# A change to a kernel

A Trainium2 kernel in raw Bass. Each change is traced through the code before it is run; then its result is given, and at the end why.

## The inputs

From the reference program:

~~~python
D_MODEL = 1024
BATCH = 1
SEQ = 512
DEPTH = 1
HEAD_DIM = 64
NSA_HEADS = 8
NSA_KV_HEADS = 2
NSA_GROUP = NSA_HEADS // NSA_KV_HEADS
SB_HEADS = 8
CMP_LEN = 32
CMP_STRIDE = 16
CMP_HIDDEN = 256
SEL_LEN = 64
SEL_TOPK = 4
WINDOW = 512
Q_BLOCK = 128
N_BUCKETS = 32
MAX_DISTANCE = 128
D_FF = 4 * D_MODEL
EPS = 1e-6
NEG = -1e30
FORCE_BONUS = 1e4
NSA_Q_W = NSA_HEADS * HEAD_DIM
NSA_KV_W = NSA_KV_HEADS * HEAD_DIM
SB_W = SB_HEADS * HEAD_DIM
SPLITS = (NSA_Q_W, 6 * NSA_KV_W, 3 * NSA_HEADS, 3 * SB_W, 2 * D_MODEL)
IN_COLS = sum(SPLITS)
kernel_name = 'hybrid_nsa_stickbreaking_block'
_drawn_inputs = setup_inputs
def setup_inputs(seed: int = 0) -> dict:
    key = jax.random.key(seed)
    ks = jax.random.split(key, 20)
    def nrm(k, shape, scale):
        return jax.random.normal(k, shape, jnp.float32) * scale
    flat_in = CMP_LEN * HEAD_DIM
    return {
        'x': nrm(ks[0], (BATCH, SEQ, D_MODEL), 1.0),
        'norm_attn': 1.0 + nrm(ks[1], (DEPTH, D_MODEL), 0.1),
        'w_in': nrm(ks[2], (DEPTH, D_MODEL, IN_COLS), D_MODEL ** -0.5),
        'rel_bias': nrm(ks[3], (N_BUCKETS, NSA_HEADS), 0.5),
        'cmp_k_pe': nrm(ks[4], (DEPTH, CMP_LEN, HEAD_DIM), 0.1),
        'cmp_k_w1': nrm(ks[5], (DEPTH, flat_in, CMP_HIDDEN), flat_in ** -0.5),
        'cmp_k_b1': nrm(ks[6], (DEPTH, CMP_HIDDEN), 0.02),
        'cmp_k_w2': nrm(ks[7], (DEPTH, CMP_HIDDEN, HEAD_DIM), CMP_HIDDEN ** -0.5),
        'cmp_v_pe': nrm(ks[8], (DEPTH, CMP_LEN, HEAD_DIM), 0.1),
        'cmp_v_w1': nrm(ks[9], (DEPTH, flat_in, CMP_HIDDEN), flat_in ** -0.5),
        'cmp_v_b1': nrm(ks[10], (DEPTH, CMP_HIDDEN), 0.02),
        'cmp_v_w2': nrm(ks[11], (DEPTH, CMP_HIDDEN, HEAD_DIM), CMP_HIDDEN ** -0.5),
        'w_up_nsa': nrm(ks[12], (DEPTH, NSA_Q_W, D_MODEL), NSA_Q_W ** -0.5),
        'w_up_sb': nrm(ks[13], (DEPTH, SB_W, D_MODEL), SB_W ** -0.5),
        'w_out': nrm(ks[14], (DEPTH, D_MODEL, D_MODEL), D_MODEL ** -0.5),
        'norm_mlp': 1.0 + nrm(ks[15], (DEPTH, D_MODEL), 0.1),
        'w_ff1': nrm(ks[16], (DEPTH, D_MODEL, D_FF), D_MODEL ** -0.5),
        'w_ff2': nrm(ks[17], (DEPTH, D_FF, D_MODEL), D_FF ** -0.5),
        'norm_final': 1.0 + nrm(ks[18], (D_MODEL,), 0.1),
    }
def setup_inputs(seed=0):
    import zlib
    import numpy as np
    out = dict(_drawn_inputs(seed))
    spreads = {}
    factors = {'cmp_k_pe': 24.838, 'cmp_k_b1': 64.0, 'cmp_v_pe': 3.828, 'cmp_v_b1': 8.0}
    for name, (base, spread) in spreads.items():
        noise = np.random.default_rng([zlib.crc32(name.encode()), seed]).standard_normal(out[name].shape)
        drawn = base * np.exp(spread * noise) if base else spread * noise
        out[name] = __import__('jax').numpy.asarray(drawn.astype(out[name].dtype))
    for name, factor in factors.items():
        out[name] = (out[name] * factor).astype(out[name].dtype)
    return out
~~~

## The kernel

This version passes the check below. Parts that the changes do not touch are left out, as marked.

~~~python
import math
from contextlib import ExitStack
import numpy as np
import concourse.bass as bass
from concourse import mybir
F32 = mybir.dt.float32
F32R = mybir.dt.float32r
BF16 = mybir.dt.bfloat16
U32 = mybir.dt.uint32
ALU = mybir.AluOpType
ACT = mybir.ActivationFunctionType
AX = mybir.AxisListType
P = 128
T = 512
D = 1024
KT = D // P
RT = T // P
DH = 64
H = 8
G = 2
HG = H // G
PAIRS = 4
CL, CS = 32, 16
NC = (T - CL) // CS + 1
CM = 256
CI = CL * DH // P
NB = T // 64
TOPK = 4
BUCKETS = 32
FT = 4 * D // P
QF = 4
EPS = 1e-6
ALL = slice(0, P)
GROUP = [slice(0, DH), slice(DH, P)]
HALF = [slice(0, T // 2), slice(T // 2, T)]
BIG = 1e30
FORCE = 1e4
P_CK, P_CV, P_V, P_KS, P_KW, P_QN = 0, 1, 2, 4, 5, 6
P_SV, P_SQK, P_GM = 10, 14, 22
P_UP = P_GM + 16
P_OUT = P_UP + 8
P_FF = P_OUT + 8
FF_ORDER = [(1, 0), (1, 1), (2, 0), (1, 2), (2, 1), (1, 3), (2, 2), (2, 3)]
NPANEL = P_FF + 8 * len(FF_ORDER)
RING = 4
GM_IN_ATT = 12
GM_SB = 4
UNITS = PAIRS * 2 * G * RT
SB_BEFORE = [24, 8] + [12] * 6
SB_BEHIND = [12, 4] + [0] * 6
NS_PRODUCTS = [0, 0, 24] + [3, 1, 3, 3, 3, 1, 3, 3, 3, 1, 2, 3, 3, 1, 3, 3, 3, 1, 2, 3] * 3 + [0]
CMP_TRANSPOSE = [0, 2, 5, 7]
def bank_plan():
    order = [(("pan", 0), 0), (("pan", 1), 1), (("v", 0), 2), ("rms", 5), (("v", 1), 3), ("vec0", 6), ("vec1", 7),
             ("rcol", 4), ("gn", 7), (("pan", 4), 0), ("gnT", 3), (("pan", 5), 1), ("dt", 6),
             ("hid", 5), (("pan", 6), 0), (("pan", 7), 1), ("hidT", 6),
             (("pan", 8), 0), ("kcvc", 7), (("pan", 9), 1)]
    sv = [(("sv", i), 2 + i % 2) for i in range(4)]
    cs = [(("cs", r), 4 + r % 2) for r in range(RT)]
    ct = [(("ct", r), 7 - r % 2) for r in range(RT)]
    order += [sv[0], sv[1], cs[0], sv[2], sv[3], cs[1]]
    for i in range(8):
        order.append((("pan", P_SQK + i), i % 2 + (4 if i >= 6 else 0)))
        if i in CMP_TRANSPOSE:
            order.append(ct[CMP_TRANSPOSE.index(i)])
        if i in (1, 3):
            order.append(cs[2 + i // 2])
    order += [(("z", h, i), 3 * (h % 2) + i) for h in range(H) for i in range(3)]
    order += [(("osb", p), 6) for p in range(PAIRS)]
    order += [(("gm", i), 6 if i > GM_SB and i % 2 == 0 else 7) for i in range(16)]
    order += [(("s", u), u % 3) for u in range(UNITS)]
    order += [(("t", u), 3 + u % 2) for u in range(UNITS)]
    order += [(("ons", p), 5) for p in range(PAIRS)]
    for n in range(KT):
        order += [(("up0", n), 2 * (n % 2)), (("up1", n), 2 * (n % 2) + 1)]
    order += [(("out", n), 4 + n % 2) for n in range(KT)]
    order += [("rms2", 6)]
    for s, (which, q) in enumerate(FF_ORDER):
        order += [(("ff", s, n), n % 4 if which == 1 else 4 + n % 2) for n in range(8 if s < 7 else 4)]
    order += [(("end", t, n), 4 * t + n) for t in range(2) for n in range(4)]
    order += [(("rms3", t), t) for t in range(2)]
    seen, use = {}, {}
    for name, b in order:
        assert name not in use, name
        use[name] = (b, seen.get(b, 0))
        seen[b] = seen.get(b, 0) + 1
    return use
USE = bank_plan()
# ... lines 89 to 102 left out
def later_use(name, i):
    b, use = USE[name]
    bi, per_i = USE[name[:-1] + (name[-1] + RING,)]
    assert b == bi
    return [b, use + (per_i - use) * i]
def ff_use(stage, n, q, i):
    b, use = USE[("ff", stage, n)]
    bq, per_q = USE[("ff", stage + 2, n)]
    bi, per_i = USE[("ff", stage, n + RING)]
    assert b == bq == bi
    return [b, use + (per_q - use) * q + (per_i - use) * i]
def unit(u):
    run, r = divmod(u, RT)
    p, bg = divmod(run, 2 * G)
    return p, bg // G, bg % G, r, run
def block_kernel(nc, xT, panels, w_gn, norms, rel_bias, pe, w1, b1, w2, onehot, cst, outT):
    with ExitStack() as ctx:
        top = [nc.sbuf_base + (-nc.sbuf_base) % 64]
        fence = ctx.enter_context(nc.sbuf_tensor("arena", [P, (nc.sbuf_usable_end - top[0] - 256) // 4], F32))
        limit = nc.sbuf_usable_end
        def place(name, shape, dt=F32, at=None):
            size = int(np.prod(shape[1:])) * (2 if dt == BF16 else 4)
            size += (-size) % 64
            start = top[0] if at is None else at
            if at is None:
                top[0] += size
            assert start + size <= limit, (name, start + size - limit)
            return nc.alloc_sbuf_tensor_at(name, shape, dt, offset=start)
        def sem(name):
            return ctx.enter_context(nc.semaphore(name))
# ... lines 133 to 153 left out
        at_sbk = top[0]
        sk = [place(f"sk{i}", [P, PAIRS, T], F32R) for i in range(2)]
        at_sbv = top[0]
        sv = place("sv", [P, RT, H * DH])
        nv = place("nv", [P, RT, 2, P])
        at_g = top[0]
# ... lines 160 to 177 left out
        vc = place("vc", [P, G, DH])
        maskT = place("maskT", [P, 2, P], F32R)
        nmin = place("nmin", [P, 4])
        rsum = place("rsum", [P, 4])
        rec = place("rec", [P, 4])
        at_pct = top[0]
        pct = place("pct", [P, G, T])
        sq_lo = [sq_l, place("sq_l_odd", [P, PAIRS, T], F32R)]
        ckv = place("ckv", [P, 2, T], at=at_pct)
        xs = place("xs", [P, KT, T], at=at_gm)
        x2 = [place(f"x2{i}", [P, G, T], at=at_gm + 4096 * i) for i in range(2)]
        bm = [place(f"bm{i}", [P, CI, G * 32], at=at_gm + 8192 + 4096 * i) for i in range(2)]
        oneh = place("oneh", [BUCKETS + 1, 2 * T], at=at_gm + 16384)
        vec = place("vec", [H, 2 * T], at=at_gm + 20480)
# ... lines 192 to 221 left out
        kd1 = place("kd1", [P, 2, T], F32R, at=tmp_at)
        sq_odd[1] = place("sq_odd1", [P, T], F32R, at=tmp_at)
        KOFF = [0, T, 2 * T, T + 3 * P]
        KLEN = [T - P * k for k in range(RT)]
        SBW = 2 * T + 2 * P
        behind_gm = at_gm + 2048 * GM_SB
        ew = [place(f"ew{i}", [P, SBW], at=at_g + 5120 * i) for i in range(2)]
        sp_h = [place(f"sp_h{i}", [P, SBW], F32R, at=(at_g + 10240, behind_gm)[i]) for i in range(2)]
        sp_l = [place(f"sp_l{i}", [P, SBW], F32R, at=behind_gm + 5120 * (i + 1)) for i in range(2)]
        ns = [place(f"ns{i}", [P, T], at=at_sbk + 2048 * i) for i in range(4)]
        pt = [place(f"pt{i}", [P, RT, T], at=at_sbk + 8192 + 8192 * i) for i in range(2)]
        gm2 = place("gm2", [P, 16 - GM_IN_ATT, T], at=at_g)
        mx = [place(f"mx{i}", [P, T], at=at_sbk + 16384 + 2048 * i) for i in range(4)]
        x_res = place("x_res", [P, KT, T], at=at_sbk)
        h2h = place("h2h", [P, KT, T], F32R, at=at_q)
        h2l = place("h2l", [P, KT, T], F32R, at=at_q + 16384)
        r_h = place("r_h", [P, 2 * 8, T], F32R, at=at_sbv)
# ... lines 239 to 241 left out
        bank = [ctx.enter_context(nc.psum_tensor(f"bank{i}", [P, T], F32)) for i in range(8)]
        full = [sem(f"bank{i}_full") for i in range(8)]
        free = [sem(f"bank{i}_free") for i in range(8)]
        def where(name):
            return name if isinstance(name, list) else USE[name]
        def claim(eng, name):
            b, n = where(name)
            if not (isinstance(n, int) and n == 0):
                eng.wait_ge(free[b], n)
            return bank[b]
        def filled(ins, name):
            ins.then_inc(full[where(name)[0]], 1)
        def result(eng, name):
            b, n = where(name)
            eng.wait_ge(full[b], n + 1)
            return bank[b]
        def emptied(ins, name):
            ins.then_inc(free[where(name)[0]], 1)
        def stored(eng, name):
            b, n = where(name)
            eng.wait_ge(free[b], n + 1)
        x_in = [sem(f"x_in{i}") for i in range(KT)]
        small_in, table_in, cst_in, gn_in, cmp_in = sem("norms_in"), sem("bias_table_in"), sem("constants_in"), sem("gate_weights_in"), sem("cmp_weights_in")
# ... lines 265 to 272 left out
        rst, gn_split, gate_st = sem("rstd_ready"), sem("gate_weights_split"), sem("branch_gate_steps")
        t_in, t_hi = sem("scaled_in_bank"), sem("scaled_hi")
        bm_done, hid_act, kc_cp, kc_split = sem("block_matrices"), sem("hidden_gelu"), sem("kc_copied"), sem("kc_split")
        c_bias, c_min, c_sub, c_exp, c_pready, c_link = sem("cmp_bias"), sem("cmp_min"), sem("cmp_less_min"), sem("cmp_exp"), sem("cmp_probs"), sem("cmp_links")
        q_twice, k_twice = sem("stick_queries_twice"), sem("keys_twice")
        zc, ze, zl, zs = sem("z_clamped"), sem("z_exp"), sem("z_log"), sem("softplus")
        zh, zlo, c_acc, pv_sb = sem("softplus_hi"), sem("softplus_lo"), sem("stick_sums"), sem("stick_pv_first_half")
        o_hi = sem("mixer_out_hi")
        s_exp, s_rec, s_nrm, s_pv = sem("scores_exp"), sem("sum_reciprocal"), sem("probs_ready"), sem("sparse_pv")
        sig_done, mxs, m_hi, m_lo = sem("gates"), sem("mixed"), sem("mixed_hi"), sem("mixed_lo")
        x_sq, x_ss, h2hi, h2lo, rs2 = sem("x_squared"), sem("x_sqsum"), sem("h2_hi"), sem("h2_lo"), sem("rstd2_ready")
        r_pos, r_sc, r_hi, r_lo = sem("relu"), sem("relu_squared"), sem("r_hi"), sem("r_lo")
        y_sq, y_ss, rs3, y_fin = sem("y_squared"), sem("y_sqsum"), sem("rstd3_ready"), sem("y_final")
        vf = nc.dram_tensor("bias_by_distance", [H, 2 * T], F32, kind="Internal").ap()
        def gate_tile(i):
            return gm[:, i, :] if i < GM_IN_ATT else gm2[:, i - GM_IN_ATT, :]
        SB_A = [(0, 0, T), (1, T, 2 * T), (2, 2 * T, SBW)]
        def stick_pv_done(eng, h):
            if h % 2:
                result(eng, ("osb", h // 2))
            else:
                eng.wait_ge(pv_sb, h // 2 + 1)
        def sparse_pv_done(eng, run):
            p, bg = divmod(run, 2 * G)
            if bg == 2 * G - 1:
                result(eng, ("ons", p))
            else:
                eng.wait_ge(s_pv, (2 * G - 1) * p + bg + 1)
        block = ctx.enter_context(nc.Block())
        @block.sync
        def _(sp):
            def panel(p, i=0):
                if p >= RING:
                    sp.wait_ge(w_used, p - RING + 1 + RING * i)
                sp.dma_start(wraw[p % RING][:], panels[p + RING * i].rearrange("p (k m) -> p k m", k=8)).then_inc(w_in[p % RING], 16)
            def panel_loop(first, last):
                rounds = (last - first) // RING
                with sp.Fori(0, rounds) as i:
                    for j in range(RING):
                        panel(first + j, i)
                for p in range(first + RING * rounds, last):
                    panel(p)
            for k in range(KT):
                if k < 2:
                    sp.dma_start(wraw[0][:, 4 * k:4 * k + 4], panels[0].rearrange("p (k m) -> p k m", k=8)[:, 4 * k:4 * k + 4]).then_inc([first_in, w_in[0]][k], 16)
                sp.dma_start(xs[:, k, :], xT[:, k, :]).then_inc(x_in[k], 16)
                if k == 3:
                    panel(1)
            panel(2)
            panel(3)
            sp.dma_start(relx[0:BUCKETS, :], rel_bias).then_inc(table_in, 16)
            sp.dma_start(oneh[:], onehot).then_inc(table_in, 16)
            sp.dma_start(ident[:], cst[:, 2 * P + 2 * T:3 * P + 2 * T]).then_inc(table_in, 16)
            sp.dma_start(gns[:], w_gn).then_inc(gn_in, 16)
            sp.dma_start(pes[:], pe).then_inc(cmp_in, 16)
            sp.dma_start(b1s[:], b1).then_inc(cmp_in, 16)
            sp.dma_start(w2k[:, :, 0, :], w2[0]).then_inc(cmp_in, 16)
            sp.dma_start(w2k[:, :, 1, :], w2[0]).then_inc(cmp_in, 16)
            sp.dma_start(w2v[:], w2[1]).then_inc(cmp_in, 16)
            panel(RING)
            panel(RING + 1)
            for i in range(2):
                sp.dma_start(w1s[i][:], w1[i]).then_inc(cmp_in, 16)
            sp.dma_start(cstb[:], cst[:, 0:2 * P + 2 * T]).then_inc(cst_in, 16)
            sp.dma_start(tables[:], cst[:, 3 * P + 2 * T:]).then_inc(cst_in, 16)
            panel_loop(RING + 2, P_GM + GM_SB + 4)
            for q in range(PAIRS):
                stick_pv_done(sp, H - 1 if q else H - 2)
                sp.dma_start(hank[:, q], bass.AP(vf.tensor, 3 * P + 2 * T * q, [[1, P], [HG * 2 * T, G], [1, T]])).then_inc(hank_in[q], 16)
            panel_loop(P_GM + GM_SB + 4, P_UP)
            sparse_pv_done(sp, 4 * PAIRS - 1)
            panel_loop(P_UP, P_UP + RING)
            for n in range(RING):
                sp.dma_start(x_res[:, 2 * n:2 * n + 2], xT[:, 2 * n:2 * n + 2, :]).then_inc(xres_in, 16)
                panel(P_UP + RING + n)
            panel_loop(P_UP + 2 * RING, NPANEL)
            for t in range(2):
                for n in range(KT):
                    sp.wait_ge(y_fin, KT * t + n + 1)
                    sp.dma_start(outT[:, n, HALF[t]], x_res[:, n, HALF[t]]).then_inc(out_sem, 16)
            sp.wait_ge(out_sem, 16 * 2 * KT)
        @block.gpsimd
        def _(pool):
            def low(p, i=0):
                s = p % RING
                pool.wait_ge(w_hi, p + 1 + RING * i)
                nc.gpsimd.tensor_tensor(wlo[:, s], wraw[s][:], whi[:, s].bitcast(F32), ALU.subtract).then_inc(w_lo, 1)
            for got, done, half in ((first_hi, first_lo, slice(0, 4)), (w_hi, w_lo, slice(4, 8))):
                pool.wait_ge(got, 1)
                nc.gpsimd.tensor_tensor(wlo[:, 0, half], wraw[0][:, half], whi[:, 0, half].bitcast(F32), ALU.subtract).then_inc(done, 1)
            rounds = (NPANEL - 1) // RING
            with pool.Fori(0, rounds) as i:
                for p in range(1, RING + 1):
                    low(p, i)
            for p in range(RING * rounds + 1, NPANEL):
                low(p)
        @block.scalar
        def _(act):
            A = nc.scalar.activation
            def exp_and_ln():
                nc.scalar.preload_act_table_set("natural_log_exp_and_others")
            exp_and_ln()
            act.dma_start(nrm[:], norms).then_inc(small_in, 16)
            def split(p):
                s = p % RING
                act.wait_ge(w_in[s], 16 * (p // RING + 1))
                if p >= RING:
                    result(act, panel_product(p - RING))
                A(whi[:, s], wraw[s][:], ACT.Copy).then_inc(w_hi, 1)
            def split_half(p, half):
                s = p % RING
                if half == 0:
                    act.wait_ge(w_in[s], 16 * (p // RING + 1))
                    result(act, panel_product(p - RING))
                ins = A(whi[:, s, 4 * half:4 * half + 4], wraw[s][:, 4 * half:4 * half + 4], ACT.Copy)
                if half == 1:
                    ins.then_inc(w_hi, 1)
            def split_next(stage, n, q, i):
                p = P_FF + 8 * stage + n + RING
                s = p % RING
                act.wait_ge(w_in[s], 16 * (p // RING + 1) + 16 * (4 * q + i))
                result(act, ff_use(stage, n, q, i))
                A(whi[:, s], wraw[s][:], ACT.Copy).then_inc(w_hi, 1)
# ... lines 396 to 426 left out
            def round_tmp(p, *parts):
                act.wait_ge(t_in, nt[0] + 1)
                b = bank[USE[("pan", p)][0]]
                for a, dst in parts:
                    ins = A(dst, b[a, :], ACT.Copy)
                ins.then_inc(t_hi, 1)
                nt[0] += 1
            def cmp_exp(r):
                act.wait_ge(c_sub, r + 1)
                A(c_p[:, r % 2, :, 0:NC], c_t[:], ACT.Exp, scale=-1.0).then_inc(c_exp, 1)
            for i in range(2):
                stored(act, ("pan", i))
# ... lines 439 to 465 left out
            def queries_twice(p):
                for o in range(2):
                    A(sq_odd[p % 2][GROUP[o]], sq_h[GROUP[1], p], ACT.Copy).then_inc(q_twice, 1)
                act.wait_ge(q_twice, 3 * p + 2)
                A(sq_h[GROUP[1], p], sq_h[GROUP[0], p], ACT.Copy).then_inc(q_twice, 1)
# ... lines 471 to 480 left out
                if i in (1, 3):
                    cmp_exp(2 + i // 2)
            def stick_weights(h):
                act.wait_ge(c_acc, h + 1)
                act.wait_ge(zlo, 3 * h + 3)
                for i, lo, hi in SB_A:
                    emptied(A(ew[h % 2][:, lo:hi], bank[3 * (h % 2) + i][:, 0:hi - lo], ACT.Exp), ("z", h, i))
            def stick_out_high(p):
                A(sq_h[:, p], result(act, ("osb", p))[:], ACT.Copy).then_inc(o_hi, 1)
            for h in range(H):
                w = ew[h % 2]
                if h % 2 == 1 and h >= 3:
                    stick_out_high((h - 3) // 2)
                for i, lo, hi in SB_A:
                    act.wait_ge(zc, 3 * h + i + 1)
                    A(w[:, lo:hi], w[:, lo:hi], ACT.Exp).then_inc(ze, 1)
                for i, lo, hi in SB_A:
                    act.wait_ge(ze, 3 * h + i + 1)
                    A(w[:, lo:hi], w[:, lo:hi], ACT.Ln, bias=onec[:], scale=1.0).then_inc(zl, 1)
                if h:
                    stick_weights(h - 1)
                for i, lo, hi in SB_A:
                    act.wait_ge(zs, 3 * h + i + 1)
                    A(sp_h[h % 2][:, lo:hi], w[:, lo:hi], ACT.Copy).then_inc(zh, 1)
                if h % 2 == 0 and h // 2 + 1 < PAIRS:
                    stored(act, ("pan", P_SQK + 7))
# ... lines 507 to 516 left out
            for i in range(UNITS + 5):
# ... lines 518 to 524 left out
                if i >= 9 and i % 10 in (9, 1) and i < UNITS:
                    split_half(P_GM + GM_SB + RING + (i - 9) // 10, i % 10 % 9)
                u = i - 3
                if 0 <= u < UNITS:
                    r, run = unit(u)[3:]
                    ps = result(act, ("t", u))
                    if run >= 2 and r == 0:
                        sparse_pv_done(act, run - 2)
                    emptied(A(pt[run % 2][:, 0:r + 1, P * r:P * r + P],
                              ps[:, 0:P * (r + 1)].rearrange("p (k t) -> p k t", k=r + 1), ACT.Copy), ("t", u))
                if i >= 16 and i % 16 == 4:
                    p = i // 16 - 1
                    A(qn[0][:, p], result(act, ("ons", p))[:], ACT.Copy).then_inc(o_hi, 1)
            for i in range(16):
                j = i // 2 + 8 * (i % 2)
# ... lines 540 to 560 left out
            stored(act, "rms2")
            A(rstd_b[:], rstd_b[:], ACT.Exp, scale=-1.0).then_inc(rs2, 1)
            def hidden_high(n, nr, row):
                act.wait_ge(r_sc, nr + 1)
                A(r_h[:, row], tmp[:, n % 2], ACT.Copy).then_inc(r_hi, 1)
# ... lines 566 to 598 left out
        def _(dve):
            V = nc.vector
# ... lines 601 to 632 left out
            def values(name, i, dst, width):
                ps = result(dve, name)
                for a in range(2):
                    r = 2 * i + a
                    ins = V.tensor_scalar(dst[r], ps[:, width * a:width * a + width], rcol[:, r:r + 1], None, ALU.mult)
                emptied(ins, name)
# ... lines 639 to 663 left out
            def evac(name, scale, *parts):
                i = nt[0]
                nt[0] += 1
                ps = result(dve, name)
                V.scalar_tensor_tensor(out=ps[:], in0=ps[:], scalar=scale, in1=rstd_b[:],
                                       op0=ALU.mult, op1=ALU.mult).then_inc(t_in, 1)
                dve.wait_ge(t_in, i + 1)
                dve.wait_ge(t_hi, i + 1)
                for a, lo, hi in parts:
                    ins = V.tensor_tensor(lo, ps[a, :], hi.bitcast(F32), ALU.subtract)
                emptied(ins, name)
            def evac_queries(j):
                evac(("pan", P_QN + j), -DH ** -0.5, *((GROUP[g], qn[g][GROUP[1 - g], j], qn[g][GROUP[g], j]) for g in range(G)))
# ... lines 677 to 702 left out
            def cmp_scores(r):
                dview = dmat[:, :, 30 + 8 * r - NC + 1:30 + 8 * r + 1][:, :, ::-1]
                if r:
                    dve.wait_ge(c_exp, r)
                ps = result(dve, ("cs", r))[:].rearrange("p (h a c) -> p h a c", h=H, a=2)
                V.tensor_tensor(c_t[:], ps[:, :, 0, 0:NC], dview, ALU.add).then_inc(c_bias, 1)
                dve.wait_ge(c_bias, r + 1)
                emptied(V.tensor_tensor(c_t[:], ps[:, :, 1, 0:NC], c_t[:], ALU.add), ("cs", r))
                stored(dve, ("cs", r))
                V.tensor_reduce(c_m[:, 0, :], c_t[:], AX.X, ALU.min).then_inc(c_min, 1)
                dve.wait_ge(c_min, r + 1)
                V.tensor_tensor(c_t[:], c_t[:], c_m[:, 0, :].unsqueeze(2).to_broadcast([P, H, NC]), ALU.subtract).then_inc(c_sub, 1)
            sel = [0]
            def step(ins):
                sel[0] += 1
                ins.then_inc(c_link, 1)
                dve.wait_ge(c_link, sel[0])
# ... lines 720 to 747 left out
            def ct_read(r):
                ps = result(dve, ("ct", r))
                ins = V.tensor_copy(pct[:, :, P * r:P * r + P], ps[:, 0:2 * P].rearrange("p (g t) -> p g t", g=G))
                if r >= 2:
                    ins = V.tensor_copy(maskT[0:2 * NB, r - 2, :], ps[0:2 * NB, 2 * P:3 * P])
                emptied(ins, ("ct", r))
# ... lines 754 to 756 left out
            def sb_values(i):
                values(("sv", i), i % 2, [sv[:, r, 2 * P * (i // 2):2 * P * (i // 2) + 2 * P] for r in range(RT)], 2 * P)
# ... lines 759 to 781 left out
            def gate_logit(i):
                if i == GM_SB:
                    stick_pv_done(dve, H - 1)
                emptied(V.tensor_tensor(gate_tile(i), result(dve, ("gm", i))[:], rstd_b[:], ALU.mult), ("gm", i))
            def o_low(name, hi, lo, n):
                ps = result(dve, name)
                dve.wait_ge(o_hi, n + 1)
                emptied(V.tensor_tensor(lo, ps[:], hi.bitcast(F32), ALU.subtract), name)
            for h in range(H):
                w, b = ew[h % 2], 3 * (h % 2)
                if h >= 2:
                    stick_pv_done(dve, h - 2)
                for i, lo, hi in SB_A:
                    result(dve, ("z", h, i))
                    V.tensor_scalar(w[:, lo:hi], bank[b + i][:, 0:hi - lo], 40.0, None, ALU.min).then_inc(zc, 1)
                if h % 2 == 1 and h >= 3:
                    o_low(("osb", (h - 3) // 2), sq_h[:, (h - 3) // 2], sq_l[:, (h - 3) // 2], (h - 3) // 2)
                if h % 2 == 0 and h:
                    gate_logit(h // 2)
                for i, lo, hi in SB_A:
                    dve.wait_ge(zl, 3 * h + i + 1)
                    V.tensor_tensor(w[:, lo:hi], bank[b + i][:, 0:hi - lo], w[:, lo:hi], ALU.max).then_inc(zs, 1)
                if h == 0:
                    gate_logit(0)
                for i, lo, hi in SB_A:
                    dve.wait_ge(zh, 3 * h + i + 1)
                    V.tensor_tensor(sp_l[h % 2][:, lo:hi], w[:, lo:hi], sp_h[h % 2][:, lo:hi].bitcast(F32), ALU.subtract).then_inc(zlo, 1)
            gate_logit(GM_SB)
            o_low(("osb", PAIRS - 1), sq_h[:, PAIRS - 1], sq_l[:, PAIRS - 1], PAIRS - 1)
            for i in range(UNITS + 5):
                if i < UNITS:
                    p, br, g, r, run = unit(i)
                    n = P * (r + 1)
# ... lines 815 to 822 left out
                if 0 <= u < UNITS:
# ... lines 824 to 828 left out
                    V.tensor_scalar(ns[u % 4][:, 0:n], ns[u % 4][:, 0:n], rec[:, u % 4:u % 4 + 1],
                                    gate[:, r, g * HG + p, 2 - br:3 - br], ALU.mult, ALU.mult).then_inc(s_nrm, 1)
                if i % 10 == 3:
                    gate_logit(GM_SB + 1 + i // 10)
# ... lines 833 to 837 left out
            for n in range(KT):
# ... lines 839 to 849 left out
                dve.wait_ge(m_hi, n + 1)
                V.tensor_tensor(hl[:, n], a[:], hh[:, n].bitcast(F32), ALU.subtract).then_inc(m_lo, 1)
            dve.wait_ge(xres_in, 16 * RING)
            def add_sq(n, sq, acc, got, done):
                dve.wait_ge(got, n + 1)
                if n == 0:
                    V.tensor_copy(acc, sq).then_inc(done, 1)
                else:
                    dve.wait_ge(done, n)
                    V.tensor_tensor(acc, acc, sq, ALU.add).then_inc(done, 1)
            for n in range(KT):
# ... lines 861 to 865 left out
                V.scalar_tensor_tensor(out=h2l[:, n], in0=x_res[:, n], scalar=nrm[:, 1, n:n + 1], in1=h2h[:, n].bitcast(F32),
                                       op0=ALU.mult, op1=ALU.subtract).then_inc(h2lo, 1)
            dve.wait_ge(rs2, 1)
            def hidden_tile(name, n, nr, row, peeled=False):
                t = tmp[:, n % 2]
                ps = result(dve, name)
                if not (peeled and n < 2):
                    dve.wait_ge(r_lo, nr - 1)
                V.tensor_scalar(t, ps[:], 0.0, None, ALU.max).then_inc(r_pos, 1)
                dve.wait_ge(r_pos, nr + 1)
                emptied(V.tensor_tensor(t, ps[:], t, ALU.mult), name)
                stored(dve, name)
                V.tensor_tensor(t, t, rstd_b[:], ALU.mult).then_inc(r_sc, 1)
                dve.wait_ge(r_hi, nr + 1)
                V.tensor_tensor(r_l[:, row], t, r_h[:, row].bitcast(F32), ALU.subtract).then_inc(r_lo, 1)
            def add_product(name, n):
                ps = result(dve, name)
                emptied(V.tensor_tensor(x_res[:, n], ps[:], x_res[:, n], ALU.add), name)
# ... lines 884 to 895 left out
            def final_norm(t):
                c = HALF[t]
                dve.wait_ge(rs3, t + 1)
                for n in range(KT):
                    V.scalar_tensor_tensor(out=x_res[:, n, c], in0=x_res[:, n, c], scalar=nrm[:, 2, n:n + 1], in1=tmp[:, 0, c],
                                           op0=ALU.mult, op1=ALU.mult).then_inc(y_fin, 1)
# ... lines 902 to 911 left out
        def _(pe_):
            M = nc.tensor.matmul
            def three(out, lh, ll, rh, rl, start, stop, **kw):
                M(out, ll, rh, start=start, stop=False, **kw)
                M(out, lh, rl, start=False, stop=False, **kw)
                return M(out, lh, rh, start=False, stop=stop, **kw)
# ... lines 918 to 1017 left out
            def cmp_scores(r):
                pe_.wait_ge(kc_split, 2)
                stored(pe_, ("pan", P_QN + 3))
                b = claim(pe_, ("cs", r))
                for h in range(H):
                    g, j = divmod(h, HG)
                    ins = M(b[:, 64 * h:64 * h + 64], qn[g][:, j, P * r:P * r + P], kc[:, g].rearrange("p a c -> p (a c)"),
                            start=True, stop=True)
                filled(ins, ("cs", r))
            def cmp_transpose(r):
                b = claim(pe_, ("ct", r))
                pe_.wait_ge(c_pready, [1, 2, 4, 6][r])
                for g in range(G):
                    ins = nc.tensor.transpose(b[:, P * g:P * g + P], c_g[:, r % 2, HG * g:HG * g + HG, :].rearrange("p j c -> p (j c)"), ident[:])
                if r >= 2:
                    ins = nc.tensor.transpose(b[0:2 * NB, 2 * P:3 * P], c_k[:].rearrange("p g n -> p (g n)"), ident[:])
                filled(ins, ("ct", r))
# ... lines 1035 to 1044 left out
            def gate_products(first, count):
                while count:
                    i, m = divmod(first, 24)
                    n = min(count, 24 - m)
                    panel(P_GM + i, ("gm", i), hh, hl, m, m + n)
                    first, count = first + n, count - n
            def logits(h):
                p, odd = divmod(h, 2)
                keys = sk[odd]
                queries = sq_odd[p % 2][:] if odd else sq_h[:, p]
                b = 3 * odd
                for i in range(3):
                    claim(pe_, ("z", h, i))
                stored(pe_, ("pan", P_SQK + 2 * p + 1))
                pe_.wait_ge(q_twice, 3 * p + 3)
                for k in (0, 1, 3, 2):
                    o = bank[b + KOFF[k] // T][:, KOFF[k] % T:KOFF[k] % T + KLEN[k]]
                    kk = slice(P * k, P * k + P)
                    M(o, keys[:, p, kk], queries[:, P * k:T], start=(k != 3), stop=False, skip_group_check=True)
                    M(o, keys[:, p, kk], sq_lo[odd][:, p, P * k:T], start=False, stop=False, skip_group_check=True)
                    ins = M(o[:, 0:P], ident_r[:], diag_r[:], start=False, stop=False, skip_group_check=True)
                    if k != 1:
                        filled(ins, ("z", h, KOFF[k] // T))
            def stick_sums(h):
                b = 3 * (h % 2)
                pe_.wait_ge(zlo, 3 * h + 3)
                for k in range(RT):
                    for j in range(k, RT):
                        c = KOFF[k] % T + P * (j - k)
                        o = bank[b + KOFF[k] // T][:, c:c + KLEN[j]]
                        w = negtri if j == k else negones
                        for part in (sp_l, sp_h):
                            ins = M(o, w[:], part[h % 2][:, KOFF[j]:KOFF[j] + KLEN[j]], start=False, stop=False, skip_group_check=True)
                ins.then_inc(c_acc, 1)
            def stick_pv(h):
                p, half = divmod(h, 2)
                for i in range(3):
                    stored(pe_, ("z", h, i))
                if half == 0:
                    claim(pe_, ("osb", p))
                o = bank[USE[("osb", p)][0]]
                for k in range(RT):
                    ins = M(o[64 * half:64 * half + 64, P * k:T], sv[:, k, DH * h:DH * h + DH],
                            ew[h % 2][:, KOFF[k]:KOFF[k] + KLEN[k]], start=(k == 0), stop=(k == RT - 1), skip_group_check=True)
                if half == 1:
                    filled(ins, ("osb", p))
                else:
                    ins.then_inc(pv_sb, 1)
            pe_.wait_ge(cast_done, 5)
            pe_.wait_ge(zero_done, 5)
            stored(pe_, ("sv", 2))
            stored(pe_, ("sv", 3))
            logits(0)
            gate_done = 0
            for h in range(H):
                gate_products(gate_done, SB_BEFORE[h])
                gate_done += SB_BEFORE[h]
                if h + 1 < H:
                    logits(h + 1)
                if h:
                    stick_pv(h - 1)
                gate_products(gate_done, SB_BEHIND[h])
                gate_done += SB_BEHIND[h]
                stick_sums(h)
            def scores(u):
                p, br, g, r, run = unit(u)
                n = P * (r + 1)
                b = bank[USE[("s", u)][0]]
                claim(pe_, ("s", u))
                masked = br == 1 and r >= 2
                M(b[:, 0:n], qn[g][:, p, P * r:P * r + P], (kn_h, kd1)[g][:, br, 0:n], start=True, stop=False)
                ins = M(b[:, 0:n], qn[g][:, p, P * r:P * r + P], kn_l[g][:, br, 0:n], start=False, stop=not masked)
                if masked:
                    stored(pe_, ("ct", r))
                    ins = M(b[:, 0:n], maskT[:, r - 2, :], blk_r[:, g, 0:n], start=False, stop=True)
                filled(ins, ("s", u))
            pe_.wait_ge(k_twice, 3)
            scores(0)
            scores(1)
            stick_pv(H - 1)
            def turn(u):
                p, br, g, r, run = unit(u)
                b = bank[USE[("t", u)][0]]
                claim(pe_, ("t", u))
                pe_.wait_ge(s_nrm, u + 1)
                for k in range(r + 1):
                    ins = nc.tensor.transpose(b[:, P * k:P * k + P], ns[u % 4][:, P * k:P * k + P], ident[:])
                filled(ins, ("t", u))
            def sparse_pv(run):
                p, bg = divmod(run, 2 * G)
                br, g = divmod(bg, G)
                o = bank[USE[("ons", p)][0]]
                if bg == 0:
                    claim(pe_, ("ons", p))
                    stored(pe_, ("ct", RT - 2))
                    stored(pe_, ("ct", RT - 1))
                    for gg in range(G):
                        a = slice(32 * p, 32 * p + 32)
                        M(o[64 * gg:64 * gg + 64, :], vc[a, gg, :], pct[a, gg, :], start=True, stop=False, skip_group_check=True)
                stored(pe_, ("t", RT * run + RT - 2))
                stored(pe_, ("t", RT * run + RT - 1))
                for k in range(RT):
                    ins = M(o[64 * g:64 * g + 64, P * k:T], nv[:, k, 1 - br, 64 * g:64 * g + 64], pt[run % 2][:, k, P * k:T],
                            start=False, stop=(k == RT - 1), skip_group_check=True)
                if bg == 2 * G - 1:
                    filled(ins, ("ons", p))
                else:
                    ins.then_inc(s_pv, 1)
            for i in range(UNITS + 5):
                if i < UNITS:
                    if i > 1:
                        scores(i)
                    gate_products(gate_done, NS_PRODUCTS[i])
                    gate_done += NS_PRODUCTS[i]
                if 0 <= i - 2 < UNITS:
                    turn(i - 2)
                u = i - 4
                if 0 <= u < UNITS and u % 4 == 3:
                    sparse_pv(u // 4)
            gate_products(24 * GM_IN_ATT, 24 * (16 - GM_IN_ATT))
            stored(pe_, ("osb", PAIRS - 1))
            stored(pe_, ("ons", PAIRS - 1))
            with pe_.Fori(0, KT // RING) as i:
                for n in range(RING):
                    p = P_UP + n
# ... lines 1170 to 1202 left out
            def total(t):
                b = claim(pe_, ("rms3", t))
                pe_.wait_ge(y_ss, 8 + 4 * t)
                filled(M(b[:, HALF[t]], ones[:], fin_ss[:, HALF[t]], start=True, stop=True), ("rms3", t))
# ... lines 1207 to 1212 left out
def bucket(n):
    exact = BUCKETS // 2
    if n < exact:
        return n
    return min(BUCKETS - 1, exact + int(math.log(n / exact) / math.log(128 / exact) * (BUCKETS - exact)))
# ... lines 1218 to 1241 left out
def kernel(**inputs):
# ... lines 1243 to 1248 left out
    def cols(m):
        n = m.shape[1] // P
        return m.reshape(KT, P, n, P).transpose(2, 1, 0, 3).reshape(n, P, KT * P)
    def kvc(i):
        return w_in[:, kv + P * i:kv + P * i + P]
# ... lines 1254 to 1281 left out
    args = [nc.dram_tensor(k, v.shape, mybir.dt.from_np(v.dtype), kind="ExternalInput").ap() for k, v in arrays.items()]
    args.append(nc.dram_tensor("out_0_dram", (P, KT, T), F32, kind="ExternalOutput").ap())
# ... lines 1284 to 1288 left out
~~~

## The check

Each version is built for the chip and then run in the instruction-level simulator with its race detector on. The run must end, and the outputs must be finite and agree with the reference within bounds. A version can fail by a data race, a semaphore race, a deadlock, NaN or inf, wrong values, a read of memory that it has not written, or a refusal by the build. The simulator fills memory that was never written with NaN and refuses most reads of bytes that still belong to an earlier tile. The race detector takes semaphore waits and drains, with what follows from them, as order. Queue order serves between TensorE's matmuls and transposes, except in the row-tile case below; on another engine it does not order a compute instruction's write after an earlier compute instruction's read, whatever the distance. It also counts as data races, when nothing orders them, two engines on one PSUM bank and 32-partition quadrant, reads included; two matmuls from different row tiles of one tiling mode into one bank and quadrant; and two Pool instructions in which different Q7 cores both read or both write the same 16 partitions, the cores being counted from each operand's start partition. A wait on an engine's compute instruction covers its earlier compute instructions. Most reads of SBUF or PSUM bytes last written under another tensor's name are refused, padding included.

## Change 1, to the kernel above

~~~diff
--- before.py
+++ after.py
@@ -48,7 +48,7 @@
 UNITS = PAIRS * 2 * G * RT
 SB_BEFORE = [24, 8] + [12] * 6
 SB_BEHIND = [12, 4] + [0] * 6
-NS_PRODUCTS = [0, 0, 24] + [3, 1, 3, 3, 3, 1, 3, 3, 3, 1, 2, 3, 3, 1, 3, 3, 3, 1, 2, 3] * 3 + [0]
+NS_PRODUCTS = [0, 0, 24] + ([1, 3, 2, 3, 2, 3, 2, 3] * 8)[:58] + [4, 3, 0]
 CMP_TRANSPOSE = [0, 2, 5, 7]
 def bank_plan():
     order = [(("pan", 0), 0), (("pan", 1), 1), (("v", 0), 2), ("rms", 5), (("v", 1), 3), ("vec0", 6), ("vec1", 7),
@@ -182,6 +182,7 @@
         rec = place("rec", [P, 4])
         at_pct = top[0]
         pct = place("pct", [P, G, T])
+        at_odd = top[0]
         sq_lo = [sq_l, place("sq_l_odd", [P, PAIRS, T], F32R)]
         ckv = place("ckv", [P, 2, T], at=at_pct)
         xs = place("xs", [P, KT, T], at=at_gm)
@@ -225,11 +226,22 @@
         KLEN = [T - P * k for k in range(RT)]
         SBW = 2 * T + 2 * P
         behind_gm = at_gm + 2048 * GM_SB
-        ew = [place(f"ew{i}", [P, SBW], at=at_g + 5120 * i) for i in range(2)]
-        sp_h = [place(f"sp_h{i}", [P, SBW], F32R, at=(at_g + 10240, behind_gm)[i]) for i in range(2)]
-        sp_l = [place(f"sp_l{i}", [P, SBW], F32R, at=behind_gm + 5120 * (i + 1)) for i in range(2)]
-        ns = [place(f"ns{i}", [P, T], at=at_sbk + 2048 * i) for i in range(4)]
-        pt = [place(f"pt{i}", [P, RT, T], at=at_sbk + 8192 + 8192 * i) for i in range(2)]
+        at_ew = [at_g, at_g + 5120, at_g + 10240, behind_gm + 10240]
+        ew = [place(f"ew{i}", [P, SBW], at=at_ew[i]) for i in range(4)]
+        sp_h = [place(f"sp_h{i}", [P, SBW], F32R, at=behind_gm + 5120 * (1 - i)) for i in range(2)]
+        sp_l = [place(f"sp_l{i}", [P, SBW], F32R, at=at_ew[i]) for i in range(4)]
+        ns = [place(f"ns{i}", [P, T], at=at_odd + 2048 * i) for i in range(4)]
+        ptp = [place(f"pt{i}", [P, RT + 1, T], at=at_sbk + 10240 * i) for i in range(2)]
+        def probs(run, k):
+            if run % 2 == 0:
+                return ptp[run // 2 % 2][:, k, P * k:T]
+            return ptp[run // 2 % 2][:, RT - k, 0:T - P * k]
+        def probs_tile(run, r):
+            t = ptp[run // 2 % 2]
+            if run % 2 == 0:
+                return t[:, 0:r + 1, P * r:P * r + P]
+            last = t[:, RT, P * r:P * r + P]
+            return bass.AP(last.tensor, last.offset, [list(last.ap[0]), [-(T + P), r + 1], [1, P]])
         gm2 = place("gm2", [P, 16 - GM_IN_ATT, T], at=at_g)
         mx = [place(f"mx{i}", [P, T], at=at_sbk + 16384 + 2048 * i) for i in range(4)]
         x_res = place("x_res", [P, KT, T], at=at_sbk)
@@ -276,7 +288,7 @@
         c_bias, c_min, c_sub, c_exp, c_pready, c_link = sem("cmp_bias"), sem("cmp_min"), sem("cmp_less_min"), sem("cmp_exp"), sem("cmp_probs"), sem("cmp_links")
         q_twice, k_twice = sem("stick_queries_twice"), sem("keys_twice")
         zc, ze, zl, zs = sem("z_clamped"), sem("z_exp"), sem("z_log"), sem("softplus")
-        zh, zlo, c_acc, pv_sb = sem("softplus_hi"), sem("softplus_lo"), sem("stick_sums"), sem("stick_pv_first_half")
+        zh, zlo, c_acc = sem("softplus_hi"), sem("softplus_lo"), sem("stick_sums")
         o_hi = sem("mixer_out_hi")
         s_exp, s_rec, s_nrm, s_pv = sem("scores_exp"), sem("sum_reciprocal"), sem("probs_ready"), sem("sparse_pv")
         sig_done, mxs, m_hi, m_lo = sem("gates"), sem("mixed"), sem("mixed_hi"), sem("mixed_lo")
@@ -288,16 +300,13 @@
             return gm[:, i, :] if i < GM_IN_ATT else gm2[:, i - GM_IN_ATT, :]
         SB_A = [(0, 0, T), (1, T, 2 * T), (2, 2 * T, SBW)]
         def stick_pv_done(eng, h):
-            if h % 2:
-                result(eng, ("osb", h // 2))
-            else:
-                eng.wait_ge(pv_sb, h // 2 + 1)
+            result(eng, ("osb", h // 2))
         def sparse_pv_done(eng, run):
-            p, bg = divmod(run, 2 * G)
-            if bg == 2 * G - 1:
+            p, br = divmod(run // 2, 2)
+            if br:
                 result(eng, ("ons", p))
             else:
-                eng.wait_ge(s_pv, (2 * G - 1) * p + bg + 1)
+                eng.wait_ge(s_pv, p + 1)
         block = ctx.enter_context(nc.Block())
         @block.sync
         def _(sp):
@@ -337,7 +346,7 @@
             sp.dma_start(tables[:], cst[:, 3 * P + 2 * T:]).then_inc(cst_in, 16)
             panel_loop(RING + 2, P_GM + GM_SB + 4)
             for q in range(PAIRS):
-                stick_pv_done(sp, H - 1 if q else H - 2)
+                stick_pv_done(sp, H - 1 if q >= 2 else H - 3)
                 sp.dma_start(hank[:, q], bass.AP(vf.tensor, 3 * P + 2 * T * q, [[1, P], [HG * 2 * T, G], [1, T]])).then_inc(hank_in[q], 16)
             panel_loop(P_GM + GM_SB + 4, P_UP)
             sparse_pv_done(sp, 4 * PAIRS - 1)
@@ -484,11 +493,11 @@
                 act.wait_ge(c_acc, h + 1)
                 act.wait_ge(zlo, 3 * h + 3)
                 for i, lo, hi in SB_A:
-                    emptied(A(ew[h % 2][:, lo:hi], bank[3 * (h % 2) + i][:, 0:hi - lo], ACT.Exp), ("z", h, i))
+                    emptied(A(ew[h % 4][:, lo:hi], bank[3 * (h % 2) + i][:, 0:hi - lo], ACT.Exp), ("z", h, i))
             def stick_out_high(p):
                 A(sq_h[:, p], result(act, ("osb", p))[:], ACT.Copy).then_inc(o_hi, 1)
             for h in range(H):
-                w = ew[h % 2]
+                w = ew[h % 4]
                 if h % 2 == 1 and h >= 3:
                     stick_out_high((h - 3) // 2)
                 for i, lo, hi in SB_A:
@@ -528,9 +537,9 @@
                 if 0 <= u < UNITS:
                     r, run = unit(u)[3:]
                     ps = result(act, ("t", u))
-                    if run >= 2 and r == 0:
-                        sparse_pv_done(act, run - 2)
-                    emptied(A(pt[run % 2][:, 0:r + 1, P * r:P * r + P],
+                    if run >= 4 and run % 2 == 0 and r == 0:
+                        sparse_pv_done(act, run - 4)
+                    emptied(A(probs_tile(run, r),
                               ps[:, 0:P * (r + 1)].rearrange("p (k t) -> p k t", k=r + 1), ACT.Copy), ("t", u))
                 if i >= 16 and i % 16 == 4:
                     p = i // 16 - 1
@@ -788,9 +797,9 @@
                 dve.wait_ge(o_hi, n + 1)
                 emptied(V.tensor_tensor(lo, ps[:], hi.bitcast(F32), ALU.subtract), name)
             for h in range(H):
-                w, b = ew[h % 2], 3 * (h % 2)
-                if h >= 2:
-                    stick_pv_done(dve, h - 2)
+                w, b = ew[h % 4], 3 * (h % 2)
+                if h >= 4:
+                    stick_pv_done(dve, h - 4)
                 for i, lo, hi in SB_A:
                     result(dve, ("z", h, i))
                     V.tensor_scalar(w[:, lo:hi], bank[b + i][:, 0:hi - lo], 40.0, None, ALU.min).then_inc(zc, 1)
@@ -805,7 +814,7 @@
                     gate_logit(0)
                 for i, lo, hi in SB_A:
                     dve.wait_ge(zh, 3 * h + i + 1)
-                    V.tensor_tensor(sp_l[h % 2][:, lo:hi], w[:, lo:hi], sp_h[h % 2][:, lo:hi].bitcast(F32), ALU.subtract).then_inc(zlo, 1)
+                    V.tensor_tensor(sp_l[h % 4][:, lo:hi], w[:, lo:hi], sp_h[h % 2][:, lo:hi].bitcast(F32), ALU.subtract).then_inc(zlo, 1)
             gate_logit(GM_SB)
             o_low(("osb", PAIRS - 1), sq_h[:, PAIRS - 1], sq_l[:, PAIRS - 1], PAIRS - 1)
             for i in range(UNITS + 5):
@@ -1073,23 +1082,20 @@
                         c = KOFF[k] % T + P * (j - k)
                         o = bank[b + KOFF[k] // T][:, c:c + KLEN[j]]
                         w = negtri if j == k else negones
-                        for part in (sp_l, sp_h):
-                            ins = M(o, w[:], part[h % 2][:, KOFF[j]:KOFF[j] + KLEN[j]], start=False, stop=False, skip_group_check=True)
+                        for part in (sp_l[h % 4], sp_h[h % 2]):
+                            ins = M(o, w[:], part[:, KOFF[j]:KOFF[j] + KLEN[j]], start=False, stop=False, skip_group_check=True)
                 ins.then_inc(c_acc, 1)
-            def stick_pv(h):
-                p, half = divmod(h, 2)
+            def stick_pv(p):
                 for i in range(3):
-                    stored(pe_, ("z", h, i))
-                if half == 0:
-                    claim(pe_, ("osb", p))
-                o = bank[USE[("osb", p)][0]]
+                    stored(pe_, ("z", 2 * p, i))
+                    stored(pe_, ("z", 2 * p + 1, i))
+                o = claim(pe_, ("osb", p))
                 for k in range(RT):
-                    ins = M(o[64 * half:64 * half + 64, P * k:T], sv[:, k, DH * h:DH * h + DH],
-                            ew[h % 2][:, KOFF[k]:KOFF[k] + KLEN[k]], start=(k == 0), stop=(k == RT - 1), skip_group_check=True)
-                if half == 1:
-                    filled(ins, ("osb", p))
-                else:
-                    ins.then_inc(pv_sb, 1)
+                    for half in range(2):
+                        h = 2 * p + half
+                        ins = M(o[64 * half:64 * half + 64, P * k:T], sv[:, k, DH * h:DH * h + DH],
+                                ew[h % 4][:, KOFF[k]:KOFF[k] + KLEN[k]], start=(k == 0), stop=(k == RT - 1), skip_group_check=True)
+                filled(ins, ("osb", p))
             pe_.wait_ge(cast_done, 5)
             pe_.wait_ge(zero_done, 5)
             stored(pe_, ("sv", 2))
@@ -1101,8 +1107,8 @@
                 gate_done += SB_BEFORE[h]
                 if h + 1 < H:
                     logits(h + 1)
-                if h:
-                    stick_pv(h - 1)
+                if h and h % 2 == 0:
+                    stick_pv(h // 2 - 1)
                 gate_products(gate_done, SB_BEHIND[h])
                 gate_done += SB_BEHIND[h]
                 stick_sums(h)
@@ -1121,7 +1127,7 @@
             pe_.wait_ge(k_twice, 3)
             scores(0)
             scores(1)
-            stick_pv(H - 1)
+            stick_pv(PAIRS - 1)
             def turn(u):
                 p, br, g, r, run = unit(u)
                 b = bank[USE[("t", u)][0]]
@@ -1130,23 +1136,23 @@
                 for k in range(r + 1):
                     ins = nc.tensor.transpose(b[:, P * k:P * k + P], ns[u % 4][:, P * k:P * k + P], ident[:])
                 filled(ins, ("t", u))
-            def sparse_pv(run):
-                p, bg = divmod(run, 2 * G)
-                br, g = divmod(bg, G)
+            def sparse_pv(pair):
+                p, br = divmod(pair, 2)
                 o = bank[USE[("ons", p)][0]]
-                if bg == 0:
+                if br == 0:
                     claim(pe_, ("ons", p))
                     stored(pe_, ("ct", RT - 2))
                     stored(pe_, ("ct", RT - 1))
-                    for gg in range(G):
+                    for g in range(G):
                         a = slice(32 * p, 32 * p + 32)
-                        M(o[64 * gg:64 * gg + 64, :], vc[a, gg, :], pct[a, gg, :], start=True, stop=False, skip_group_check=True)
-                stored(pe_, ("t", RT * run + RT - 2))
-                stored(pe_, ("t", RT * run + RT - 1))
+                        M(o[64 * g:64 * g + 64, :], vc[a, g, :], pct[a, g, :], start=True, stop=False, skip_group_check=True)
+                stored(pe_, ("t", 2 * RT * pair + 2 * RT - 2))
+                stored(pe_, ("t", 2 * RT * pair + 2 * RT - 1))
                 for k in range(RT):
-                    ins = M(o[64 * g:64 * g + 64, P * k:T], nv[:, k, 1 - br, 64 * g:64 * g + 64], pt[run % 2][:, k, P * k:T],
-                            start=False, stop=(k == RT - 1), skip_group_check=True)
-                if bg == 2 * G - 1:
+                    for g in range(G):
+                        ins = M(o[64 * g:64 * g + 64, P * k:T], nv[:, k, 1 - br, 64 * g:64 * g + 64], probs(2 * pair + g, k),
+                                start=False, stop=(k == RT - 1), skip_group_check=True)
+                if br:
                     filled(ins, ("ons", p))
                 else:
                     ins.then_inc(s_pv, 1)
@@ -1159,8 +1165,8 @@
                 if 0 <= i - 2 < UNITS:
                     turn(i - 2)
                 u = i - 4
-                if 0 <= u < UNITS and u % 4 == 3:
-                    sparse_pv(u // 4)
+                if 0 <= u < UNITS and u % (2 * RT) == 2 * RT - 1:
+                    sparse_pv(u // (2 * RT))
             gate_products(24 * GM_IN_ATT, 24 * (16 - GM_IN_ATT))
             stored(pe_, ("osb", PAIRS - 1))
             stored(pe_, ("ons", PAIRS - 1))
~~~

### Trace

1. Hunks, in order.
- `NS_PRODUCTS`: gate products per sparse turn (PE, banks 6/7).
- `at_odd`: base address of `sq_l_odd`.
- Buffers: four `ew`; four `sp_l` on the same bytes as `ew`; `sp_h` both behind the gates; `ns` to `at_odd`; `ptp`, `probs` and `probs_tile` replace `pt`.
- `pv_sb` goes; `stick_pv_done` and `sparse_pv_done` count pairs.
- SP: `hank` waits change to heads 5 and 7.
- ACT: `ew[h % 4]`; the pt wait is `run - 4`, even runs only.
- DVE: `ew[h % 4]`, `sp_l[h % 4]`, wait on `h - 4`.
- PE: `stick_sums` indexes, `stick_pv(p)` and `sparse_pv(pair)` interleave two halves.

2. `NS_PRODUCTS`. Length 3+58+3 = 64 = UNITS. Eight entries sum to 19; 56 entries give 133, then 1+3 gives 137, then 7 gives 144; with 24, 168 = 7·24, so gm5 to gm11 as before. Does a DVE `gate_logit` come before its products can be issued? Running totals after i=2: 23 at i=12, 25 at i=13; 47 at 22, 49 at 23; 71 at 32, 73 at 33; 95 at 42, 96 at 43; 118 at 52, 120 at 53; 144 at 62. DVE needs gm6 at i=13, gm7 at 23, gm8 at 33, gm9 at 43, gm10 at 53, gm11 at 63. In turn 13 PE issues `scores(13)`, then the products, then `turn(11)`. The products need no DVE work of turn 13 after the logit: `turn(10)`, before them, needs s_nrm 11, from an earlier unit than DVE's current ones (its index line is unseen).

3. Straddling chunks are new: at i=13 `first` has m=23, count 2. `n = min(count, 24 - m)` gives 1, then gm7 starts at m=0. gm7 claims bank 7, emptied of gm5 at DVE i=3. Starts fall at turns 13, 23, 33, 44, 54. `split_half` gives gm8 at i=9 and 11, gm9 at 19 and 21, gm10 at 29 and 31, gm11 at 39 and 41: ahead of use. Its own wait, `panel_product(p-RING)`, names gm5 at i=19 (done at 2), gm6 at 29 (13), gm7 at 39 (23). No cycle.

4. Addresses. SBW=1280, 5120 bytes. ew0 to ew2 fill at_g+0..15360, formerly ew0, ew1 and sp_h0. sp_h1 is at behind_gm, sp_h0 at +5120, ew3 at +10240..15360; with behind_gm = at_gm+8192 the end is at_gm+23552, below the 12 gate tiles' 24576. ACT now first writes at_gm+13312 (sp_h0) where DVE wrote before: it waits `zs`, whose DVE instruction followed z0, which followed PE's earlier work. ew2 is first written by DVE at h=2, after `zh` waits covering ACT's earlier work.

5. Does sharing bytes between `ew` and `sp_l` lose data or trip the name rule? For head h: DVE min writes ew; ACT Exp and Ln work in place; DVE max writes ew, `zs`; ACT copies it to sp_h, `zh`; DVE waits `zh, 3 * h + i + 1` and writes sp_l over the segment it reads, element on element. PE waits `zlo, 3 * h + 3` and reads sp_l. ACT waits `c_acc, h + 1`, then writes ew in three segments covering 0..1280. PE reads ew after both z `stored` waits. Head h+4 starts with a full DVE write. Every read has its own name as last writer.

6. Reuse. DVE at h=4 and 5 waits osb 0, whose matmuls read both heads 0 and 1; at h=6 and 7, osb 1. sp_h[h%2] is rewritten by ACT after `stick_weights(h-1)`, which waited c_acc h (so sums of h-2, PE) and zlo of h-1 (so DVE's read). Closed.

7. Deadlock in the stick loop? PE at h=2: products, logits(3), stick_pv(0), sums(2). stick_pv(0) needs z0 and z1 emptied; ACT empties z1 inside its h=2, needing z2 (issued by PE at h=1) and c_acc 2 (PE h=1). logits(3) already needs z1 emptied. ACT h=3 begins with `stick_out_high(0)`, needing osb 0 from PE h=2. osb 1 claims bank 6 after `o_low` at DVE h=3, and PE issues it at h=4. DVE h=6 needs osb 1. Last: stick_pv(3) follows scores(0) and scores(1), as the old head 7 did, and gate_logit(4) waits it. The chain advances.

8. Interleaving halves in one bank: each half writes 64 partitions, quadrants 0-1 or 2-3, K=128 for both. The Trainium skill's PSUM page limits a start flag's clearing to the quadrants written, so half 1's start leaves half 0's partial sum intact. Same for sparse g, whose starts lie only in the `vc` products issued first.

9. `hank` DMA: G·T·4 = 4096 bytes per q; its placement is left out. If at at_g, q=0 and 1 cover 0..8192, in ew0 and ew1, last used by heads 4 and 5; `H - 3` waits osb 2. q=2 and 3 wait osb 3, covering heads 6 and 7. The old wait, head 6 for q=0, matches that placement.

10. `ns` at at_odd: 4·2048 = 8192, exactly sq_l_odd's bytes (4·512·4). Its reader is `logits(odd)`, last at h=7, issued before scores(0). Units' probabilities derive from bank s u, filled after it; the writing lines are left out but cannot have values sooner. `turn` reads only written columns.

11. `ptp`: 5·512·4 = 10240 each, at_sbk..+20480. sk takes 16384, so ptp1 overlays the first 4096 bytes of sv. Is sv still needed? Its last reader is stick_pv(3), before all turns; ACT writes ptp1 first for run 2 after t 8. sk's last reader, logits(7), precedes t 0. nv begins at +24576. mx and x_res arrive after ons 3.

12. Layout. Even run: slot k, columns 128k..512. Odd: slot 4-k, columns 0..512-128k. Slot 3: 384..512 against 0..384; slot 2: 256..512 against 0..256; slot 1: 128..512 against 0..128. Disjoint. Odd write for r=2: base 4·512+256, step -640: k=1 gives 1664 = slot 3, column 128 = 2·128-128; k=2 gives 1024 = slot 2, column 0. Matches `probs`. The AP keeps dim 0 from the slice; later dims stay within the 2560-element row; a negative step also appears in cmp_scores' `[::-1]`. Each read column r≥k is written.

13. Pair reuse: ACT at run 4, r 0 (i=19) waits s_pv 1, from sparse_pv(0) at PE i=11; run 6 (i=27) waits ons 0, PE i=19. Odd runs follow their even run, so the wait covers both. PE pair j at i=8j+11 waits t 8j+7, which ACT stores at i=8j+10. ons 3 fills at i=67, read at ACT i=68. s_pv is incremented once per p, as `p + 1` expects.

14. Every traced hazard has an order. The riskiest access is the sp_l write over ew, closed by `dve.wait_ge(zh, 3 * h + i + 1)` and by ACT's `c_acc` wait; next is the hand-built negative-step AP. A pass is forecast, with some doubt left in omitted placements.

Verdict before the run: it passes the check (chance of passing: 84 in 100).

### Result

The version passed the check. It also gave the right result on a Trainium2 chip.

## Why change 1 passed

A near version deadlocked:

~~~text
DeadlockException: Deadlock detected!
simulate(): machine quiescent with 19 timeline(s) still parked — deadlock:
  core 0 I-1202: parked on SemWait { wait: SyncWait { sync_type: semaphore, id: 104, ant_name: Some("bank4_full"), wait_mode: sem_ge_imm, wait_value: Some(40), wait_reg: None }, receive_overhead_ns: 8 }
  core 0 I-2617: parked on SemWait { wait: SyncWait { sync_type: semaphore, id: 107, ant_name: Some("bank7_full"), wait_mode: sem_ge_imm, wait_value: Some(14), wait_reg: None }, receive_overhead_ns: 7 }
[cut]
~~~

From that version to this one:

~~~diff
--- before.py
+++ after.py
@@ -49,5 +49,5 @@
 SB_BEFORE = [24, 8] + [12] * 6
 SB_BEHIND = [12, 4] + [0] * 6
-NS_PRODUCTS = [0, 0, 24] + ([1, 3, 2, 3, 2, 3, 2, 3] * 8)[:58] + [3, 3, 0]
+NS_PRODUCTS = [0, 0, 24] + ([1, 3, 2, 3, 2, 3, 2, 3] * 8)[:58] + [4, 3, 0]
 CMP_TRANSPOSE = [0, 2, 5, 7]
 def bank_plan():
~~~

The easiest place to break is the sum of `NS_PRODUCTS`. Turns 3 to 60 add 137 products to the first 24; `[4, 3, 0]` adds 7, so the list totals 168, seven gate tiles of 24 (gm5 to gm11). That is what keeps it right, because the next call, `gate_products(24 * GM_IN_ATT, ...)`, starts at gm12 by a fixed index and makes up nothing that was missed.

The near version's `[3, 3, 0]` gives 167, so product 23 of gm11 is never issued and, likely, gm11 is never marked filled. The message fits. On bank 7, vec1, gn, kcvc, two ct tiles, gm0 to gm4, gm5, gm7 and gm9 come first, so gm11 is use 13 and `result` waits for `bank7_full` 14. The parked wait is exactly that, DVE's `gate_logit` at turn 63. On bank 4, t 63 is use 39, so `bank4_full` 40 is ACT waiting for it; PE cannot issue `turn(63)` without `s_nrm` 64, likely queued on DVE behind the gate wait.

The rule for gate tiles is inferred from the message, since the body of `panel` on PE is left out: a gate tile's bank is marked full only with its last product. The shared buffers hold as well: `sp_l` over `ew` is ordered by the `zh` and `c_acc` waits. The near version on a chip: not run.

The trace in hindsight. Step 2 decided it: it summed the list to 168 and placed the 144th product after gm5 at turn 62, before DVE needs gm11 at 63. Step 2 leaned on an unseen `s_nrm` index, step 9 on a guessed `hank` placement, step 10 on unseen `ns` writers and step 11 on partly unseen `mx` and `x_res` users. The pass settles those for the simulator. The correct chip run also shows right results with the hand-built negative-step access pattern of `probs_tile`. Step 14 ranked `sp_l` over `ew` as riskiest; the near version broke on the count instead.

To carry over. When a list of per-turn work counts is rewritten, add it up against the fixed index at which the next part starts, and check that each tile's last product can be issued without any work that its consumer's engine does only after its wait for the tile.
